# A change to a kernel

A Trainium2 kernel in Tile. Each change is traced through the code before it is run; then its result is given, and at the end why.

## The inputs

From the reference program:

~~~python
D_MODEL = 1024
BATCH = 1
SEQ = 512
DEPTH = 2
HEAD_DIM = 64
BLOCK = 128
A_Q_HEADS = 8
A_KV_HEADS = 2
A_WINDOW = 128
B_Q_HEADS = 8
B_KV_HEADS = 2
CMP_LEN = 32
CMP_STRIDE = 16
CMP_HIDDEN = 128
SLC_LEN = 64
N_SLC = 16
N_LOCAL_SLC = 2
B_WINDOW = 512
D_FF = 2816
CONV_WIDTH = 3
ROPE_THETA = 10000.0
EPS = 1e-6
TINY = 1e-30
A_WIDTH = A_Q_HEADS * HEAD_DIM
A_KV_WIDTH = A_KV_HEADS * HEAD_DIM
B_WIDTH = B_Q_HEADS * HEAD_DIM
B_KV_WIDTH = B_KV_HEADS * HEAD_DIM
N_NSA_GATES = 3 * B_Q_HEADS
IN_SIZES = (A_WIDTH, A_KV_WIDTH, A_KV_WIDTH,
            B_WIDTH, B_KV_WIDTH, B_KV_WIDTH, B_KV_WIDTH, B_KV_WIDTH, B_KV_WIDTH, B_KV_WIDTH,
            N_NSA_GATES, D_MODEL, D_MODEL)
IN_COLS = sum(IN_SIZES)
SSM_HEAD_DIM = 64
SSM_HEADS = D_MODEL // SSM_HEAD_DIM
SSM_WIDTH = SSM_HEADS * SSM_HEAD_DIM
SSM_GROUPS = 2
SSM_STATE = 128
SSM_CONV = 7
SSM_CHUNK = 128
ATTN_HEAD_DIM = 64
ATTN_HEADS = D_MODEL // ATTN_HEAD_DIM
ATTN_KV_HEADS = ATTN_HEADS // 4
WINDOW = 128
def setup_inputs(seed=0):
    out = dict(first_inputs(seed))
    for name, value in second_inputs(seed + 1).items():
        if name != "x":
            out[name + "_2"] = value
    return out
def setup_inputs(seed=0):
    import zlib
    import numpy as np
    out = dict(_drawn_inputs(seed))
    spreads = {}
    factors = {'cmp_b1': 3.645,
     'ffn_conv_b': 4.15,
     'conv_b_2': 8.0,
     'd_skip_2': 2.67,
     'attn_sink_2': 8.0,
     'ffn_conv_b_2': 8.0,
     'rel_bias_2': 2.743}
    for name, (base, spread) in spreads.items():
        noise = np.random.default_rng([zlib.crc32(name.encode()), seed]).standard_normal(out[name].shape)
        drawn = base * np.exp(spread * noise) if base else spread * noise
        out[name] = __import__('jax').numpy.asarray(drawn.astype(out[name].dtype))
    for name, factor in factors.items():
        out[name] = (out[name] * factor).astype(out[name].dtype)
    return out
~~~

## The kernel

This version passes the check below. Parts that the changes do not touch are left out, as marked.

~~~python
import math
from contextlib import ExitStack
import numpy as np
import concourse.bass as bass
import concourse.tile as tile
from concourse import mybir
from concourse._compat import with_exitstack
F32 = mybir.dt.float32
F32R = mybir.dt.float32r
I32 = mybir.dt.int32
AF = mybir.ActivationFunctionType
OP = mybir.AluOpType
AX = mybir.AxisListType
T = 512
D = 1024
KT = 8
FT = 22
CH = 8
# ... lines 19 to 28 left out
def _plan():
# ... lines 30 to 32 left out
    def proj(name, l, off, n=128):
        for k in range(KT):
            plan.append((name, l, k * 128, [(off, n)]))
    def group(name, l, cols):
        for k in range(KT):
            for c in cols:
                plan.append((name, l, k * 128, c))
    def ffn(up, dn, l):
# ... lines 41 to 43 left out
        def down(h):
            for m in range(KT):
                for k in range(11):
                    plan.append((dn, l, (11 * h + k) * 128, [(128 * m, 128)]))
# ... lines 48 to 54 left out
    for l in range(2):
# ... lines 56 to 67 left out
        for m in range(KT):
            for k in range(4):
                plan.append(("w_branch_a", l, k * 128, [(128 * m, 128)]))
        for m in range(KT):
            proj("w_in", l, gb + 128 * m)
        for m in range(KT):
            for k in range(4):
                plan.append(("w_branch_b", l, k * 128, [(128 * m, 128)]))
# ... lines 76 to 78 left out
    for l in range(2):
# ... lines 80 to 94 left out
        for h in range(2):
            for m in range(KT):
                for k in range(KT):
                    plan.append(("w_out_2", l, (8 * h + k) * 128, [(128 * m, 128)]))
# ... lines 99 to 114 left out
def _consts():
    parts = []
    pos = 0
    def add(name, a):
# ... lines 119 to 121 left out
        parts.append(a)
# ... lines 123 to 164 left out
NP2 = _layout(P2, [("n1", 8), ("n2", 8), ("cw", 84), ("cb", 12), ("sn", 8), ("fw", 66), ("fb", 22),
# ... lines 166 to 170 left out
def _params(A):
    out = []
    for l in range(2):
        out.append(np.concatenate([
# ... lines 175 to 178 left out
    for l in range(2):
        out.append(np.concatenate([
# ... lines 181 to 186 left out
def trunk_kernel(ctx: ExitStack, tc: tile.TileContext, xT, positions, wts, cst_d, oh_d, rb_d, cw1_d,
# ... lines 188 to 191 left out
    V, A, G, PE = nc.vector, nc.scalar, nc.gpsimd, nc.tensor
    cpool = ctx.enter_context(tc.tile_pool(name="cpool", bufs=1))
    ppool = ctx.enter_context(tc.tile_pool(name="ppool", bufs=2))
    wpool = ctx.enter_context(tc.tile_pool(name="wpool", bufs=4))
# ... lines 196 to 198 left out
    def big(name, dt=F32):
        return pools["t"].tile([128, T], dt, tag="t", name=name)
# ... lines 201 to 203 left out
    def bank(name, hold=False):
# ... lines 205 to 208 left out
        else:
            banks.append(b)
        return t
    def free(t):
        banks.append(held.pop(id(t))[0])
    busy = {"act": False}
    class Stream:
# ... lines 216 to 230 left out
        def conv(self, upto):
            while self.conved < min(upto, NCHUNK):
# ... lines 233 to 235 left out
                lo = wpool.tile([128, CH * 128], F32R, tag="wl", name="wl", bufs=4)
                if busy["act"]:
                    G.tensor_copy(h, r)
                else:
                    A.activation(h, r, AF.Copy)
                G.tensor_sub(lo, r, h.bitcast(F32))
                self.hl[c] = (h, lo)
                self.conved += 1
        def defer(self, n, fn):
            self.later.append((self.t + n, fn))
# ... lines 246 to 254 left out
        def next(self, key):
# ... lines 256 to 264 left out
            h, lo = self.hl[c]
            s = slice(128 * i, 128 * i + 128)
            return h[:, s], lo[:, s]
# ... lines 268 to 275 left out
    def load_x(x=None, m=None):
        x = [] if x is None else x
        for i in range(KT) if m is None else (m,):
            t = big("x")
            nc.sync.dma_start(t, resid["d"][:, i, :])
            x.append(t)
# ... lines 282 to 303 left out
    def split(h, lo, src, eng_l=None, scale=None):
        if scale is None:
            A.activation(h, src, AF.Copy)
            (eng_l or V).tensor_sub(lo, src, h.bitcast(F32))
        else:
            A.activation(h, src, AF.Identity, bias=0.0, scale=scale)
            V.scalar_tensor_tensor(lo, src, scale, h.bitcast(F32), op0=OP.mult, op1=OP.subtract)
    class Squares:
# ... lines 312 to 316 left out
        def add(self, src, scale=1.0):
            q = big("sq")
            A.activation(q, src, AF.Square, scale=scale)
            if self.i < 2 or (self.late and self.i == self.n - 1):
                self.p.append(q)
# ... lines 322 to 336 left out
    def rstd_a(sq, n, act=False):
# ... lines 338 to 342 left out
        r4 = small(4, "rs")
        if act:
            A.activation(v, v, AF.Sqrt, bias=epst, scale=1.0 / n)
            V.reciprocal(r4, v)
            return r4
        t4 = small(4, "rt")
        V.tensor_scalar(v, v, 1.0 / n, EPS, op0=OP.mult, op1=OP.add)
        V.tensor_scalar(r4.bitcast(I32), v.bitcast(I32), -0.5, float(0x5F3759DF), op0=OP.mult, op1=OP.add)
        for _ in range(3):
            V.tensor_mul(t4, r4, r4)
            V.scalar_tensor_tensor(t4, t4, -0.5, v, op0=OP.mult, op1=OP.mult)
            V.scalar_tensor_tensor(r4, t4, 1.5, r4, op0=OP.add, op1=OP.mult)
        return r4
    def spread(r4):
        pb = bank("statb", True)
        for j in range(4):
            PE.transpose(pb[:, 128 * j:128 * j + 128], r4[:, j:j + 1].to_broadcast([128, 128]), ident)
        return pb
    def rstd_b(r4, name="R"):
        R = big(name)
        pb = spread(r4)
        V.tensor_copy(R, pb)
        free(pb)
        return R
    def rstd(sq, n, name="R"):
        return rstd_b(rstd_a(sq, n), name)
    def mm3(acc, w, x, first, last):
        wh, wl = w
        xh, xl = x
        PE.matmul(acc, wh, xh, start=first, stop=False)
        PE.matmul(acc, wl, xh, start=False, stop=False)
        PE.matmul(acc, wh, xl, start=False, stop=last)
    def dense(keys, hs, evac):
        acc = bank("acc", True)
        n = len(hs)
        for k in range(n):
            mm3(acc, W.next(keys(k)), hs[k], k == 0, k == n - 1)
            if k < n - 1:
                yield
        late = evac(acc)
        free(acc)
        if late:
            late()
        yield
    def dense_group(keys, hs, evacs, sq, store, x=None, after=None):
        accs = [bank("acc", True) for _ in range(4)]
        n = len(hs)
        for k in range(n):
            for acc in accs:
                mm3(acc, W.next(keys(k)), hs[k], k == 0, k == n - 1)
            if x is not None and k < 4:
                sq.add(x[2 * k])
                sq.add(x[2 * k + 1])
        r4 = rstd_a(sq, D)
        def finish():
            store["R"] = rstd_b(r4)
            late = [ev(acc) for acc, ev in zip(accs, evacs)]
            for acc in accs:
                free(acc)
            for f in late:
                if f:
                    f()
            if after:
                after()
        W.defer(5, finish)
    def run(gen):
        for _ in gen:
            pass
    def run_some(gen, n):
        for _ in range(n):
            next(gen)
    def prep(x, gcol, late=False):
        hs, sq = [], Squares(late=late)
        def f(m):
            h, lo = big("h", F32R), big("hl", F32R)
            split(h, lo, x[m], scale=gcol[:, m:m + 1])
            hs.append((h, lo))
        return hs, sq, f
    def chain(*gens):
        for g in gens:
            yield from g
    LAG = (0, 3, 6)
    class Fill:
        def __init__(self, gen):
            self.gen = gen
        def step(self, n):
            for _ in range(n):
                if self.gen is None:
                    return
                try:
                    next(self.gen)
                except StopIteration:
                    self.gen = None
        def finish(self):
            if self.gen is not None:
                run(self.gen)
                self.gen = None
    def run_units(units, lags, fill, per, tail=0, prep=()):
        n = len(units)
        pend = {}
        prep = sorted(prep, key=lambda e: e[0])
# ... lines 444 to 451 stand in the diff
                    for d, f in units[u][k]() or []:
                        pend.setdefault(step + d, []).append(f)
                    acc += (per(u) if callable(per) else per) / len(lags)
                    fill.step(int(acc))
                    acc -= int(acc)
            for f in pend.pop(step, []):
                f()
            if step >= n + lags[-1] - 1:
                fill.step(tail)
            step += 1
    LO, HI = slice(0, 64), slice(64, 128)
    def pieces_of(gen, n):
        return [lambda: next(gen, None)] * n
    def stack_q(X, h, get):
        r = get()
        rows, other = ((LO, HI), (HI, LO))[h % 2]
        X[h] = t = big("X", F32R)
        A.activation(t[rows], r[rows], AF.Copy)
        yield
        V.tensor_sub(t[other], r[rows], t[rows].bitcast(F32))
    def stack_k(K, g, get):
        r = get()
        rows, other = ((LO, HI), (HI, LO))[g % 2]
        K[g] = h, lo = big("KH", F32R), big("KL", F32R)
        A.activation(h[rows], r[rows], AF.Copy)
        yield
        V.tensor_copy(h[other], h[rows])
        yield
        V.tensor_sub(lo[rows], r[rows], h[rows].bitcast(F32))
        yield
        V.tensor_copy(lo[other], lo[rows])
    def at(step, every, fns):
        return [(step + every * i, fn) for i, fn in enumerate(fns)]
    def scores(sp, w, X, K, i, k0):
        x = X[:, 128 * i:128 * i + 128]
        PE.matmul(sp[:, 0:w], x, K[0][:, k0:k0 + w], start=True, stop=False)
        PE.matmul(sp[:, 0:w], x, K[1][:, k0:k0 + w], start=False, stop=True)
    evac_flip = [0]
    def copy_alt(dst, src, pat="AV"):
        e = pat[evac_flip[0] % len(pat)]
        evac_flip[0] += 1
        if e == "A":
            A.activation(dst, src, AF.Copy)
        else:
            V.tensor_copy(dst, src)
    def key(name, l, col=None):
        return lambda k: (name, l, 128 * k)
    rope = {}
    def rope_tables():
        posi = big("posi", I32)
        nc.sync.dma_start(posi, positions)
        yield
        ang = big("ang")
        V.tensor_copy(ang, posi)
        V.tensor_scalar(ang, ang, C("invf"), None, op0=OP.mult)
        yield
        parts2pi = []
        rest = 2 * math.pi
        for bits in (8, 8, 8):
            e = math.frexp(rest)[1]
            c = math.floor(rest * 2.0 ** (bits - e)) / 2.0 ** (bits - e)
            parts2pi.append(c)
            rest -= c
        parts2pi.append(float(np.float32(rest)))
        MAGIC = 12582912.0
        k = big("kq")
        for sc in (4096.0, 1.0):
            V.tensor_scalar(k, ang, 1.0 / (2 * math.pi * sc), MAGIC, op0=OP.mult, op1=OP.add)
            V.tensor_scalar(k, k, -MAGIC, None, op0=OP.add)
            yield
            for c in parts2pi:
                V.scalar_tensor_tensor(ang, k, -c * sc, ang, op0=OP.mult, op1=OP.add)
                yield
        V.tensor_scalar(ang, ang, math.pi, -math.pi, op0=OP.min, op1=OP.max)
        yield
        neg = big("neg")
        V.scalar_tensor_tensor(neg, ang, -1.0, ang, op0=OP.mult, op1=OP.min)
        V.tensor_scalar(neg, neg, math.pi / 2, None, op0=OP.add)
        yield
        yield
        cs, sn = cpool.tile([128, T], F32, name="cosT"), cpool.tile([128, T], F32, name="sinT")
        A.activation(cs, neg, AF.Sin)
        A.activation(sn, ang, AF.Sin, scale=C("sign"))
        rope["cos"], rope["sin"] = cs, sn
    def layer1(l, x, hs, sq, gnext, side):
        P = prm[1, l]
        def pc(name):
            o, n = P1[name]
            return P[:, o:o + n]
# ... lines 541 to 550 left out
        st = {}
        rt = rope_tables() if l == 0 else iter(())
        next(rt, None)
        def evac_r(name):
            def f(acc):
                t = big(name)
                V.tensor_mul(t, acc, st["R"])
# ... lines 558 to 567 left out
        def rotate(src, sw, name):
            r = big(name)
            V.tensor_mul(r, src, rope["cos"])
            G.tensor_mul(sw, sw, rope["sin"])
# ... lines 572 to 581 left out
        def windows(src):
            out = []
            for g in range(2):
# ... lines 585 to 587 left out
                out.append(t2)
            return out
        def add_pos(kv, t2):
            pos = pc("pos")[:, 16 * kv:16 * kv + 16]
            out = []
            for q in range(2):
# ... lines 594 to 599 left out
                out.append(gt)
            return out
        def hidden(kv, gt):
# ... lines 603 to 607 left out
            b = pc("b1")[:, kv:kv + 1]
# ... lines 609 to 624 left out
        def hidden2(kv):
            hg = cmp.pop(("hg", kv))
            w2 = pc("w2")[:, 64 * kv:64 * kv + 64]
# ... lines 628 to 692 left out
        for j in range(1, 4):
# ... lines 694 to 701 left out
            if j == 3:
                kaR = rotate(st.pop("ka"), sw.pop("ka"), "kaR")
                for g in range(2):
                    for n, fn in at(3 + 8 * g, 2, pieces_of(stack_k(kA, g, lambda: kaR), 4)):
# ... lines 706 to 741 left out
        def gate_evac(store, m):
            def f(acc):
                t = big("gx")
                V.tensor_mul(t, acc, st["R"])
# ... lines 746 to 757 left out
        V.tensor_scalar(nsink, pc("sink"), -1.0, None, op0=OP.mult)
        def finish_pair(o, dst):
# ... lines 760 to 762 left out
            h, lo = big("oh", F32R), big("ol", F32R)
            split(h, lo, pt)
            dst.append((h, lo))
# ... lines 766 to 809 left out
        pieces = [p for h in range(2, 8) for p in at(4 * h - 8, 2, head(qaR, h))]
        pieces += [p for g in range(2) for p in at(22 + 4 * g, 1, pieces_of(stack_k(kS["s"], g, lambda: ksR[0]), 4))]
        pieces += [p for h in range(2) for p in at(33 + 2 * h, 1, head(qbR, h))]
        units = []
        for a in range(4):
# ... lines 815 to 831 left out
            for e in range(2):
                h = 2 * a + e
                for i in range(4):
                    nb = 1 if i == 0 else 2
                    units.append(make_unit(o, h, i, X, kA, va, C("maskA")[:, 256 - 128 * nb:256],
# ... lines 837 to 839 left out
        f_ga.step(4)
        gates()
        for i in range(4):
            units.insert(14 + 5 * i, (lambda i=i: cmp_scores(i), lambda: None, lambda i=i: cmp_trans(i)))
        run_units(units, LAG, f_ga, 1.4, 2, pieces)
# ... lines 845 to 850 left out
        units = []
        for a in range(4):
            acc = {}
            for br, (kk, vv) in enumerate((("s", vs), ("w", vw))):
# ... lines 855 to 878 left out
                for e in range(2):
                    h = 2 * a + e
                    for i in range(4):
                        nb = i + 1
                        units.append(make_unit(o, h, i, X, kS[kk], vv, C("maskC")[:, 512 - 128 * nb:512], 0,
                                               nb, BIG, nm, den, fin if (e == 1 and i == 3) else None,
                                               br == 1 and i == 3, "AVV"))
        pieces = [p for g in range(2) for p in at(4 * g, 1, pieces_of(stack_k(kS["w"], g, lambda: kwR[0]), 4))]
        pieces += [p for a in range(1, 4) for e in range(2) for p in at(16 * a - 8 + 4 * e, 2, head(qbR, 2 * a + e))]
        run_units(units, LAG, f_br, 1.35, 2, pieces)
# ... lines 889 to 891 left out
        def mixb_evac(m):
            def f(acc):
# ... lines 894 to 896 left out
                h, lo = big("mh", F32R), big("ml", F32R)
                split(h, lo, t)
                ms.append((h, lo))
# ... lines 900 to 907 left out
        def out_evac(acc):
# ... lines 909 to 911 left out
            ys.append(y)
        x = load_x()
        for m in range(KT):
            if l == 0 and m in (1, 3, 4):
                side.step(1)
# ... lines 917 to 922 left out
        hs, sq3 = post_norm(x, ys, pc("g2"), sq2, pc("g3"), side)
# ... lines 924 to 926 left out
        cw, cb = pc("cw"), pc("cb")
        def conv(idx, name):
            def f(acc):
                u = big("u")
                V.tensor_mul(u, acc, st3["R"])
# ... lines 932 to 941 left out
        def pair(i):
# ... lines 943 to 950 left out
            for i in () if i < 2 else (0, 1, 2) if i == 2 else (i,):
# ... lines 952 to 954 left out
                h, lo = big("ah", F32R), big("al", F32R)
                split(h, lo, a)
                acts[i] = (h, lo)
        sq4 = Squares(late=True)
        ys = []
        def down(hf):
            xsr = [acts.pop(11 * hf + k) for k in range(11)]
            kk = lambda k: ("ffn_w_down", l, (11 * hf + k) * 128)
            def ev(acc):
                if hf == 0:
                    y = big("y")
                    A.activation(y, acc, AF.Copy)
                    ys.append(y)
# ... lines 968 to 973 left out
            if hf:
                hs.clear()
                xn.extend(load_x())
# ... lines 977 to 985 left out
        hs, sq = post_norm(x, ys, pc("g4"), sq4, gnext(), side)
# ... lines 987 to 995 left out
    def post_norm(x, ys, gcol, sq, gnext, side):
        side.step(1)
        r4 = rstd_a(sq, D, act=True)
        side.step(1)
        R = spread(r4)
        side.step(2)
        hs, sqn, f = prep(x, gnext)
        for m in range(KT):
            y = ys[m]
            V.scalar_tensor_tensor(y, y, gcol[:, m:m + 1], R, op0=OP.mult, op1=OP.mult)
            (V if m % 2 == 0 else G).tensor_add(x[m], x[m], y)
# ... lines 1007 to 1009 left out
        free(R)
# ... lines 1011 to 1039 left out
    def mask_tiles():
        for name in ("gt", "lt"):
            t = cpool.tile([128, 128], F32R, name=f"mask_{name}")
            A.activation(t, C(name), AF.Copy)
            masks.append(t)
    def layer2(l, x, hs, sq, gnext):
        P = prm[2, l]
        def pc(name):
            o, n = P2[name]
            return P[:, o:o + n]
        store_x(x, f"xs{l}")
        win = key("w_in_2", l)
        st = {}
        cw, cb = pc("cw"), pc("cb")
        def conv_evac(idx, name, wait=1, then=None):
            def f(acc):
                u = big("u")
                V.tensor_mul(u, acc, st["R"])
                def late():
# ... lines 1059 to 1062 left out
                    G.tensor_add(c[:, 3:T], c[:, 3:T], t[:, 0:T - 3])
                    def taps():
                        for k in (1, 2, 4, 5, 6):
                            d = k - 3
                            lo, hi = max(0, -d), min(T, T - d)
                            V.scalar_tensor_tensor(c[:, lo:hi], u[:, lo + d:hi + d],
                                                   cw[:, 12 * k + idx:12 * k + idx + 1], c[:, lo:hi], op0=OP.mult,
# ... lines 1070 to 1079 left out
        def raw_evac(name, scale=None):
            def f(acc):
                t = big(name)
                if scale is None:
                    V.tensor_mul(t, acc, st["R"])
                else:
                    V.scalar_tensor_tensor(t, acc, scale, st["R"], op0=OP.mult, op1=OP.mult)
# ... lines 1087 to 1094 left out
        def dt_all():
# ... lines 1096 to 1100 left out
            V.tensor_tensor(z.rearrange("p (c h) -> p c h", c=4), pt[:, 0:128].rearrange("p (c h) -> p c h", c=4),
                            pc("dtb")[:, None, :].to_broadcast([128, 4, 32]), OP.add)
# ... lines 1103 to 1106 left out
            A.activation(al, pc("alog"), AF.Exp)
# ... lines 1108 to 1176 left out
        def weighted(c, g, d):
            assert all(4 * g + q in xdone for q in range(4))
            xw = big("xw")
            G.tensor_tensor(v8(xw), v8(xtok[c, g]), bc64(dt["w"][d][:, c, 8 * g:8 * g + 8]), OP.mult)
# ... lines 1181 to 1191 left out
        sz = {}
        def z_evac(m):
            def f(acc):
                t = big("z")
                V.scalar_tensor_tensor(t, acc, 0.5, st["R"], op0=OP.mult, op1=OP.mult)
# ... lines 1197 to 1199 left out
                sz[m] = t
# ... lines 1201 to 1206 left out
        def k_evac(m):
            def f(acc):
                t = kT[m] = big("k")
                V.tensor_mul(t, acc, st["R"])
# ... lines 1211 to 1237 left out
        def chunk_group(c, g):
            u = {}
            t0 = 128 * c
            def S0():
                u["am"] = []
                for hb in range(2):
                    h0 = 8 * g + 4 * hb
                    am = []
                    for part in dt["adt"]:
                        t = big("adm", F32R)
                        G.tensor_tensor(t.rearrange("p (h l) -> p h l", h=4),
                                        C("le")[:, None, :].to_broadcast([128, 4, 128]),
                                        part[:, c, 0, h0:h0 + 4][:, :, None].to_broadcast([128, 4, 128]), OP.mult)
                        am.append((masks[0], t))
                        t = big("adm", F32R)
                        for hh in range(4):
                            A.activation(t[:, 128 * hh:128 * hh + 128], C("ge"), AF.Copy,
                                         scale=part[:, c, 1, h0 + hh:h0 + hh + 1])
                        am.append((masks[1], t))
                    u["am"].append(am)
                if c < 3:
                    u["xf"] = weighted(c, g, 0)
                if g == 0 and c:
                    u["xb"] = weighted(4 - c, 1, 1)
                xd = big("xd")
                G.tensor_tensor(v8(xd), v8(xtok[c, g]), bc64(pc("dsk")[:, 8 * g:8 * g + 8]), OP.mult)
                u["xd"] = xd
            def S():
                pcb = bank("cb")
                PE.matmul(pcb[:, 0:128], BT[g][:, t0:t0 + 128], CT[g][:, t0:t0 + 128], start=True, stop=True)
                cbm = small(256, "cbm", bufs=3)
                V.tensor_mul(cbm[:, 0:128], pcb[:, 0:128], C("le"))
                V.tensor_mul(cbm[:, 128:256], pcb[:, 0:128], C("ge"))
                ms = []
                for hb in range(2):
                    h0 = 8 * g + 4 * hb
                    am = u["am"][hb]
                    gp = bank("gp")
                    for j, (mask, t) in enumerate(am):
                        PE.matmul(gp, mask, t, start=(j == 0), stop=(j == 3))
                    e = big("e")
                    A.activation(e, gp, AF.Exp)
                    dm = big("dm")
                    for hh in range(4):
                        sl = slice(128 * hh, 128 * hh + 128)
                        V.tensor_scalar(dm[:, sl], cbm[:, 128:256], dt["dt"][:, c, 1, h0 + hh:h0 + hh + 1], None,
                                        op0=OP.mult)
                        V.scalar_tensor_tensor(dm[:, sl], cbm[:, 0:128], dt["dt"][:, c, 0, h0 + hh:h0 + hh + 1],
                                               dm[:, sl], op0=OP.mult, op1=OP.add)
                    V.tensor_mul(dm, dm, e)
                    ms.append(dm)
                u["m"] = ms
                if "xb" in u:
                    back_state(4 - c, 1, u["xb"])
            def Tt():
                y = u["xd"]
                for d, prev in ((0, fwd[g]), (1, bwd[c, g])):
                    if prev is None:
                        continue
                    po = bank("yo")
                    PE.matmul(po, CT[g][:, t0:t0 + 128], prev, start=True, stop=True)
                    t = big("yoff")
                    V.tensor_tensor(v8(t), v8(po), bc64(dt["e"][d][:, c, 8 * g:8 * g + 8]), OP.mult)
                    G.tensor_add(y, y, t)
                if c < 3:
                    fwd[g] = advance(fwd[g], c, g, 0, u["xf"])
            def Vv():
                yp = bank("yp")
                for hh in range(8):
                    PE.matmul(yp[:, 64 * hh:64 * hh + 64], u["m"][hh // 4][:, 128 * (hh % 4):128 * (hh % 4) + 128],
                              xtok[c, g][:, 64 * hh:64 * hh + 64], start=True, stop=True)
                V.tensor_add(u["xd"], u["xd"], yp)
                def back():
                    pt = bank("ytp")
                    for q in range(4):
                        PE.transpose(pt[:, 128 * q:128 * q + 128], u["xd"][:, 128 * q:128 * q + 128], ident)
                    yt[c, g] = pt
                    for q in range(4):
                        z = sz[4 * g + q]
                        V.tensor_mul(z[:, t0:t0 + 128], z[:, t0:t0 + 128], pt[:, 128 * q:128 * q + 128])
                if c < 3:
                    return [(2, back)]
                def squares():
                    sg = st["sq", g] = Squares(4)
                    for q in range(4):
                        sg.add(sz[4 * g + q])
# ... lines 1324 to 1345 stand in the diff
            back_state(c, 0, xws[3 - c])
            if c == 2:
                units[0][0]()
        W.flush()
        BT, CT = [st.pop("B0"), st.pop("B1")], [st.pop("C0"), st.pop("C1")]
        for m in range(8):
            st.pop(f"x{m}", None)
        units[0] = (lambda: None,) + units[0][1:]
        run_units(units, (0, 1, 2, 3), f_z, 8, 5)
        f_z.finish()
        W.flush()
        busy["act"] = True
        vtok = {}
        def v_evac(m):
            def f(acc):
                t = big("v")
                V.tensor_mul(t, acc, st["R"])
                def tokens():
                    pt = bank("vtp")
                    for j in range(4):
                        PE.transpose(pt[:, 128 * j:128 * j + 128], t[:, 128 * j:128 * j + 128], ident)
                    vtok[m] = big("vtok")
                    A.activation(vtok[m], pt, AF.Copy)
                    if m == 1:
                        hs.clear()
                W.defer(3, tokens)
            return f
        def res_evac(m):
            def f(acc):
                V.tensor_add(x[m], x[m], acc)
            return f
        x = load_x()
        f_o = Fill(chain(*[dense(win, hs, v_evac(m)) for m in range(2)],
                         *[dense(lambda k: ("w_out_2", l, 128 * k), ysT, res_evac(m)) for m in range(KT)]))
        nsink = small(16, "nsink2")
        V.tensor_scalar(nsink, pc("sink"), -1.0, None, op0=OP.mult)
        yaT = []
        bias = {}
        def load_bias(h):
            if h < 16:
                bias[h] = big("bias")
                nc.sync.dma_start(bias[h][:, 0:384], bias_d[:, h, :])
        bias["load"] = load_bias
        load_bias(0)
        load_bias(1)
        pieces = [p for h in range(2, 16) for p in at(4 * h - 8, 2, head(h))]
        pieces += rest
        pieces += [p for g in (2, 3) for p in at(17 + 8 * (g - 2), 2, pieces_of(stack_k(K, g, lambda: kT[1]), 4))]
        units = []
        for a in range(8):
            nm, den = small(8, "nm", bufs=8), small(8, "den", bufs=8)
            o = {}
            def fin(a=a, o=o, nm=nm, den=den):
                sk = small(8, "sk")
                V.tensor_tensor(sk.rearrange("p (i h) -> p i h", i=4), nm.rearrange("p (i h) -> p i h", i=4),
                                nsink[:, None, 2 * a:2 * a + 2].to_broadcast([128, 4, 2]), OP.subtract)
                A.activation(sk, sk, AF.Exp)
                def scale():
                    V.tensor_add(den, den, sk)
                    V.reciprocal(den, den)
                    o["t"] = ot = big("ot")
                    V.tensor_tensor(ot.rearrange("p (c d) -> p c d", c=8),
                                    o["ps"].rearrange("p (c d) -> p c d", c=8),
                                    den[:, :, None].to_broadcast([128, 8, 64]), OP.mult)
                    free(o["ps"])
                def back():
                    ot = o.pop("t")
                    pt = bank("opt")
                    for i in range(4):
                        PE.transpose(pt[:, 128 * i:128 * i + 128], ot[:, 128 * i:128 * i + 128], ident)
                    h, lo = big("oh", F32R), big("ol", F32R)
                    split(h, lo, pt)
                    yaT.append((h, lo))
                return [(1, scale), (3, back)]
            for e in range(2):
                h = 2 * a + e
# ... lines 1422 to 1428 stand in the diff
        hs, sq2, fprep = prep(x, pc("n2"))
        def res2_evac(m):
            def f(acc):
                V.tensor_add(x[m], x[m], acc)
                fprep(m)
                sq2.add(x[m])
            return f
        for m in range(KT):
            run(dense(lambda k: ("w_out_2", l, 1024 + 128 * k), yaT, res2_evac(m)))
        yaT.clear()
        store_x(x, f"xg{l}")
        st3 = {}
        acts = {}
        fw, fb = pc("fw"), pc("fb")
        def conv3(idx):
            def f(acc):
                u = big("u")
                V.tensor_mul(u, acc, st3["R"])
                def late():
                    c = big("c")
                    A.activation(c, u, AF.Identity, bias=fb[:, idx:idx + 1], scale=fw[:, 22 + idx:23 + idx])
                    V.scalar_tensor_tensor(c[:, 1:T], u[:, 0:T - 1], fw[:, idx:idx + 1], c[:, 1:T], op0=OP.mult,
                                           op1=OP.add)
                    V.scalar_tensor_tensor(c[:, 0:T - 1], u[:, 1:T], fw[:, 44 + idx:45 + idx], c[:, 0:T - 1],
                                           op0=OP.mult, op1=OP.add)
                    A.activation(c, c, AF.Silu)
                    st3[f"a{idx}"] = c
                return late
            return f
        def up_evac(i):
            def f(acc):
                t = big("up")
                V.tensor_mul(t, acc, st3["R"])
                st3[f"v{i}"] = t
            return f
        def pair(i):
            if i == 0:
                dense_group(key("w_up_2", l), hs, [conv3(0), up_evac(0), conv3(1), up_evac(1)],
                            sq2, st3)
            elif i > 1:
                run(dense(key("w_up_2", l), hs, conv3(i)))
                run(dense(key("w_up_2", l), hs, up_evac(i)))
            for i in () if i < 2 else (0, 1, 2) if i == 2 else (i,):
                c, t = st3.pop(f"a{i}"), st3.pop(f"v{i}")
                V.tensor_mul(c, c, t)
                h, lo = big("ah", F32R), big("al", F32R)
                split(h, lo, c)
                acts[i] = (h, lo)
        nx = {}
        def down(hf):
            xsr = [acts.pop(11 * hf + k) for k in range(11)]
            kk = lambda k: ("w_down_2", l, (11 * hf + k) * 128)
            if hf == 0:
                x[:] = load_x()
            def ev(acc):
                m = ev.m
                V.tensor_add(x[m], x[m], acc)
                if hf == 1:
                    if gnext:
                        nx["f"](m)
                    nx["sq"].add(x[m])
                ev.m += 1
            ev.m = 0
            if hf:
                hs.clear()
                nx["hs"], nx["sq"], nx["f"] = prep(x, gnext() if gnext else None, late=not gnext)
            for m in range(KT):
                g = dense(kk, xsr, ev)
                if hf and not gnext and m == KT - 1:
                    run_some(g, 6)
                    nx["sq"].sums(1)
                run(g)
        ffn_order(pair, down)
        if gnext:
            return x, nx["hs"], nx["sq"]
        R = spread(rstd_a(nx["sq"], D, act=True))
        for m in range(KT):
            o = big("out")
            V.scalar_tensor_tensor(o, x[m], pc("fin")[:, m:m + 1], R, op0=OP.mult, op1=OP.mult)
            nc.sync.dma_start(outT[:, m, :], o)
# ... lines 1509 to 1553 left out
    with tc.tile_pool(name="spool1", bufs=2) as pools["s"]:
        x = []
        hs, sq, f = prep(x, col(1, 0, P1, "g1")())
# ... lines 1557 to 1578 left out
def _arrays(inputs):
    A = {k: np.asarray(v) for k, v in inputs.items()}
# ... lines 1581 to 1592 left out
def kernel(**inputs):
# ... lines 1594 to 1597 left out
    for name, a in _arrays(inputs).items():
        arrays[f"in_{name}"] = a
        args.append(nc.dram_tensor(f"in_{name}", a.shape, mybir.dt.from_np(a.dtype), kind="ExternalInput").ap())
    args.append(nc.dram_tensor("outT", (128, KT, T), F32, kind="ExternalOutput").ap())
# ... lines 1602 to 1606 left out
~~~

## The check

Each version is built for the chip and then run in the instruction-level simulator with its race detector on. The run must end, and the outputs must be finite and agree with the reference within bounds. A version can fail by a data race, a semaphore race, a deadlock, NaN or inf, wrong values, a read of memory that it has not written, or a refusal by the build. The simulator fills memory that was never written with NaN and refuses most reads of bytes that still belong to an earlier tile. Tile gives a tile its slot at its first write; tiles of one tag take their slots in the order in which the code first writes them, while other ready work may be reordered; a deadlock over slots is found when the kernel is built.

## Change 1, to the kernel above

~~~diff
--- before.py
+++ after.py
@@ -444,8 +444,9 @@
         step = 0
         acc = 0.0
         while step < n + lags[-1] or pend:
-            if prep and prep[0][0] <= step:
-                prep.pop(0)[1]()
+            for _ in range(2):
+                if prep and prep[0][0] <= step:
+                    prep.pop(0)[1]()
             for k in reversed(range(len(lags))):
                 u = step - lags[k]
                 if 0 <= u < n:
@@ -1324,22 +1325,23 @@
                 def norm_a():
                     st["r4", g] = rstd_a(st.pop(("sq", g)), 512)
                 def norm_b():
-                    R = rstd_b(st.pop(("r4", g)), "Rg")
-                    for q in range(4):
-                        z = sz[4 * g + q]
-                        V.scalar_tensor_tensor(z, z, pc("sn")[:, 4 * g + q:4 * g + q + 1], R, op0=OP.mult,
-                                               op1=OP.mult)
-                    for q in range(4):
-                        z = sz.pop(4 * g + q)
-                        h, lo = big("sh", F32R), big("sl", F32R)
-                        split(h, lo, z)
-                        ysT.append((h, lo))
+                    st["Rg", g] = rstd_b(st.pop(("r4", g)), "Rg")
+                def norm_c(q):
+                    z = sz.pop(4 * g + q)
+                    V.scalar_tensor_tensor(z, z, pc("sn")[:, 4 * g + q:4 * g + q + 1], st["Rg", g], op0=OP.mult,
+                                           op1=OP.mult)
+                    h, lo = big("sh", F32R), big("sl", F32R)
+                    split(h, lo, z, G)
+                    ysT[4 * g + q] = (h, lo)
+                def norm_cs(at):
+                    return [(at + q, lambda q=q: norm_c(q)) for q in range(4)]
                 if g:
-                    rest.extend([(1, back), (2, squares), (4, norm_a), (7, norm_b)])
+                    rest.extend([(1, back), (2, squares), (5, norm_a), (9, norm_b)] + norm_cs(10))
                     return []
-                return [(2, back), (2, squares), (3, norm_a), (4, norm_b)]
+                rest.extend(norm_cs(2))
+                return [(2, back), (2, squares), (4, norm_a), (5, norm_b)]
             return (S0, S, Tt, Vv)
-        ysT, rest = [], []
+        ysT, rest = [None] * 8, []
         units = [chunk_group(c, g) for g in range(2) for c in range(4)]
         for c in (3, 2, 1):
             f_z.step(8)
@@ -1422,7 +1424,7 @@
                 for i in range(4):
                     units.append(gqa_unit(l, h, i, e, X, K, vtok, bias, nsink, nm, den, o,
                                           fin if (e == 1 and i == 3) else None))
-        run_units(units, LAG, f_o, lambda u: 6 if u < 3 else 0.5, 1, pieces)
+        run_units(units, LAG, f_o, lambda u: 6 if u < 3 else 0 if u < 18 else 0.65, 1, pieces)
         f_o.finish()
         busy["act"] = False
         ysT.clear()
~~~

### Trace

1. The diff in order.
 (a) `run_units`: up to two due `prep` entries per step instead of one; this touches every `run_units` call that passes `prep` entries.
 (b) `norm_b` only builds `Rg` (tag `t`, PSUM bank `statb`) into `st["Rg", g]`; new `norm_c(q)` scales one z, splits it into `sh`/`sl` with the subtraction on G, and stores by index into `ysT`. Delays change: g=1 to 1, 2, 5, 9, 10..13; g=0 to 2, 2, 4, 5, with its four `norm_c` entries placed in `rest` at 2..5.
 (c) `ysT` becomes `[None] * 8`.
 (d) The fill rate of the last `run_units` becomes 6 for u<3, 0 for u<18, then 0.65.

2. Hunk (a). Does an entry run before its due step? The guard `prep[0][0] <= step` is tested again inside the loop, so no entry runs early. Order stays the sorted order, and Python's sort is stable, so generator pieces keep their order. An entry that was backlogged now runs nearer its due step. The first layer 1 list has heads at `4*h-8` every 2 and `stack_k` at `22+4*g` every 1, the second has `stack_k` at `4*g` every 1 and heads at `16*a-8+4*e` every 2, so little backlog exists and the shift is small. The lines producing `ksR[0]` are left out; the due steps are those the author stated, and nothing printed contradicts them.

3. Hunk (b), g=0. Does `norm_b` still run? `units` holds 8 entries with lags (0,1,2,3); c=3, g=0 is unit 3, and `Vv` runs at step 6. Pending: back 8, squares 8, norm_a 10, norm_b 11. The loop condition is `step < 11 or pend`, so step 11 is entered because `pend` is non-empty, and `pend.pop(11)` runs `norm_b`. `st["Rg", 0]` is written before the attention loop starts. The list order (2, back), (2, squares) keeps back before squares at step 8, so z is multiplied first.

4. Is `rest` filled before it is read? Both `rest.extend` calls happen inside `Vv`, at steps 6 and 10 of the first `run_units`; `pieces += rest` comes afterwards. The parameter `at` of `norm_cs` shadows the helper only inside that function, which calls no helper. `lambda q=q` binds q. Each `norm_c` closes over its own g from `chunk_group`.

5. Schedule in the attention loop. `rest` in order is g0 norm_c at 2,3,4,5, then back 1, squares 2, norm_a 5, norm_b 9, norm_c 10..13. Head entries start at 0,4,8,12 and sort ahead of ties; the length of `head(h)` is left out, though `stack_q` has two parts. With two parts: step 1 back; step 2 head and norm_c(0); step 3 squares and norm_c(1); step 4 head and norm_c(2); step 5 norm_c(3) and norm_a; step 9 norm_b; steps 10 to 13 the g=1 norm_c entries, with at most a small backlog. With four parts per head, about 12 head entries fall due by step 13; with 12 from `rest` that makes 24 against a capacity of 28. Dependencies back, squares, norm_a, norm_b, norm_c keep increasing due steps.

6. Hunk (c): can `dense` read `None`? `f_o` first yields 16 times for two v products, 8 each. Fill per stage visit is 6/3 = 2 for u=0..2. Stage 0 visits steps 0..2, stage 1 steps 3..5, stage 2 steps 6..8; all other visits with u<18 add 0. The totals after steps 0..8 are 2, 4, 6, 8, 10, 12, 14, 16, 18. So advances 17 and 18, reading `ysT[0]` and `ysT[1]`, fall in step 8. They were stored at steps 2 and 3, and prep runs before fill inside a step. The indices match the old append order: 4g+q.

7. When are `ysT[4..7]` read? Fill resumes with u=18 at step 18: 0.217, 0.433, 0.65, then step 21 adds two visits and reaches 1.083. Advance 19 is at step 21 and reads `ysT[2]`; index 4 is advance 21, later still. Storage at about 10..13 precedes it by at least eight steps. `n = len(hs)` is 8 at start, so `k == n - 1` gives the stop on the last product.

8. Do the v tokens arrive in time despite the pause? `vtok[0]` is deferred 3 after advance 8; by the end of step 5 there are 12 advances, as with the old rate (the 0.5 fraction does not reach a further whole one by then). So unit 0's last stage at step 6 sees the same state. `vtok[1]` waits on advance 20, at step 24. With four KV heads, two per 128-column tile, head 8 is unit 32 and its last stage is at step 38. That closes with room to spare.

9. PSUM. The pause leaves one `acc` bank held mid-group from step 8. The old rate also left an accumulation open nearly all the time, so the held count is unchanged; in this loop `statb` is held only within `rstd_b`. Other matmuls go to other banks, and the Trainium skill's PSUM page confines the clearing by the first matmul to the bank and quadrants it writes, so the open sum survives.

10. Slots of tag `t`. At the start of attention the old code kept 8 `sh`/`sl` tiles for g=0; now there are 4 z and one `Rg`, which is 5. During steps 2..5 each z turns into two tiles, with `Rg` ending at step 5. For g=1 the same growth comes later than before. The v tile of m=1 lives on to about step 24 in place of `vtok[1]`, one for one. Does `st["Rg", g]` staying in the dictionary pin a slot? A tile's release depends on its accessors, so the last `norm_c` ends it; `st["R"]` likewise stays in `st`. The exact pool size is not printed.

11. Operand legality. `split(h, lo, z, G)` puts z, h and lo on GpSimd, all in SBUF; the Trainium skill's GPSIMD page bars only PSUM there. `norm_c` reads `Rg` as an SBUF copy made by `rstd_b`, not the bank. The z product on V and the later reads on A and G are ordered by tile dependencies. `small` tile `rs` lives from norm_a to norm_b, steps 5 to 9; no other printed `rstd_a` falls between.

12. Weighing: no fault was reached. The riskiest new access is `ysT[k]` in `dense`, closed by `0 if u < 18`, which holds advance 19 back to step 21. What remains is slot pressure and unseen producers behind the faster prep. The forecast is that the version passes.

Verdict before the run: it passes the check (chance of passing: 82 in 100).

### Result

The version passed the check.

## Why change 1 passed

A near version was refused by the build:

~~~text
ValueError: I-15457: Engine Pool is invalid for TensorScalarPtr instruction. Must be DVE. A scalar_tensor_tensor runs only on the Vector engine (DVE), and the compiler refuses the program. Use nc.vector.scalar_tensor_tensor
  line 1427, in layer2: run_units(units, LAG, f_o, lambda u: 6 if u < 3 else 0 if u < 18 else 0.65, 1, pieces)
  line 449, in run_units: prep.pop(0)[1]()
  line 1337, in <lambda>: return [(at + q, lambda q=q: norm_c(q)) for q in range(4)]
  line 1331, in norm_c: G.scalar_tensor_tensor(z, z, pc("sn")[:, 4 * g + q:4 * g + q + 1], st["Rg", g], op0=OP.mult,
~~~

From that version to this one:

~~~diff
--- before.py
+++ after.py
@@ -1329,5 +1329,5 @@
                 def norm_c(q):
                     z = sz.pop(4 * g + q)
-                    G.scalar_tensor_tensor(z, z, pc("sn")[:, 4 * g + q:4 * g + q + 1], st["Rg", g], op0=OP.mult,
+                    V.scalar_tensor_tensor(z, z, pc("sn")[:, 4 * g + q:4 * g + q + 1], st["Rg", g], op0=OP.mult,
                                            op1=OP.mult)
                     h, lo = big("sh", F32R), big("sl", F32R)
~~~

The easiest place to break was the first operation of `norm_c`. It scales z by the per-partition scalar `pc("sn")` and then by the tensor `st["Rg", g]`, using a single `scalar_tensor_tensor`. The passing version issues it as `V.scalar_tensor_tensor(z, z, ...)`.

The near version differs only by `G.scalar_tensor_tensor`, and the build refused it: "Engine Pool is invalid for TensorScalarPtr instruction. Must be DVE." The traceback goes from the attention `run_units` through `prep.pop(0)[1]()` to `norm_c`. The deciding rule comes from that message: a `scalar_tensor_tensor` runs only on the Vector engine. The refusal is by engine; the line's operands are SBUF tiles.

Work can still move to GpSimd in the same function. `split(h, lo, z, G)` is called without `scale`, so it takes the branch `(eng_l or V).tensor_sub(lo, src, h.bitcast(F32))`. That is a plain tensor subtraction on SBUF, and the passing run accepts it. With `scale` given, the other branch uses `V.scalar_tensor_tensor` whatever `eng_l` is.

The second risk is `ysT = [None] * 8`. It is held by `0 if u < 18`: advance 18, in step 8, reads `ysT[1]`, and advance 19 comes at step 21, after the stores at about 2 to 5 and 10 to 13. No run removes that pause.

On a chip. No chip run of this version is shown, and a pass in the simulator leaves that open.

The trace in hindsight. The forecast was right. Steps 6 and 7 decided it: 18 advances by step 8, the next at step 21, both as recounted. Step 11 names the operation that the near version broke, "The z product on V", but tests only memory access for GpSimd and never states that `scalar_tensor_tensor` is bound to the Vector engine; the message supplies that rule. Step 2 (layer 1 producers and heads), step 5 (length of `head(h)`), step 8 (the deferral in `W`) and step 10 (pool size) rested on left-out lines. The pass settles, for the check, the slot pressure, which the build decides, and the producers behind the faster prep.

To carry over. When a change moves elementwise work between VectorE and GpSimd, check each instruction kind against the engines the builder allows: here `tensor_sub` was accepted on GpSimd, while `scalar_tensor_tensor` was refused there even with SBUF operands.
